# A change to a kernel

A Trainium2 kernel in Tile. Each change is traced through the code before it is run; then its result is given, and at the end why.

## The inputs

From the reference program:

~~~python
D_MODEL = 1024
BATCH = 1
SEQ = 256
DEPTH = 2
GRID_W = 64
CTX_LEN = 256
MIX_WIDTH = D_MODEL
GLA_WIDTH = MIX_WIDTH // 2
GLA_HEADS = 4
GLA_DV = GLA_WIDTH // GLA_HEADS
GLA_DK = GLA_DV // 2
GLA_KDIM = GLA_HEADS * GLA_DK
GLA_GATE_RANK = 16
GLA_GATE_NORM = 16.0
GLA_CHUNK = 64
NA_WIDTH = MIX_WIDTH - GLA_WIDTH
NA_HEADS = 8
NA_DH = NA_WIDTH // NA_HEADS
NA_WIN_H = 8
NA_WIN_W = 16
ROPE_BASE = 10000.0
D_FF = 11 * D_MODEL // 4
N_EXPERTS = 8
TOP_K = 2
D_FF_EXPERT = 7 * D_MODEL // 2
N_DENSE = (DEPTH + 1) // 2
N_MOE = DEPTH // 2
EPS = 1e-6
PROJ_SIZES = (GLA_KDIM, GLA_KDIM, GLA_WIDTH, GLA_WIDTH, 2 * GLA_GATE_RANK, NA_WIDTH, NA_WIDTH, NA_WIDTH)
PROJ_TOTAL = 2 * GLA_KDIM + 2 * GLA_WIDTH + 2 * GLA_GATE_RANK + 3 * NA_WIDTH
kernel_name = "hybrid_gla_natten_moe_dit"
_drawn_inputs = setup_inputs
def setup_inputs(seed: int = 0) -> dict:
    key = jax.random.key(seed)
    ks = jax.random.split(key, 24)
    nrm = lambda k, shape, scale: jax.random.normal(k, shape, jnp.float32) * scale
    D = D_MODEL
    return {
        "x": nrm(ks[0], (BATCH, SEQ, D), 1.0),
        "c": nrm(ks[1], (BATCH, D), 1.0),
        "ctx": nrm(ks[2], (BATCH, CTX_LEN, D), 1.0),
        "c_ctx": nrm(ks[3], (D,), 1.0),
        "w_ada": nrm(ks[4], (DEPTH, D, 6 * D), 0.5 * D ** -0.5),
        "b_ada": nrm(ks[5], (DEPTH, 6 * D), 0.02),
        "g_pre_mix": 1.0 + nrm(ks[6], (DEPTH, D), 0.02),
        "g_post_mix": 1.0 + nrm(ks[7], (DEPTH, D), 0.02),
        "g_pre_ffn": 1.0 + nrm(ks[8], (DEPTH, D), 0.02),
        "g_post_ffn": 1.0 + nrm(ks[9], (DEPTH, D), 0.02),
        "w_in": nrm(ks[10], (DEPTH, D, PROJ_TOTAL), D ** -0.5),
        "gla_w_gate": nrm(ks[11], (DEPTH, 2, GLA_GATE_RANK, GLA_KDIM), GLA_GATE_RANK ** -0.5),
        "gla_b_gate": nrm(ks[12], (DEPTH, 2, GLA_KDIM), 0.1),
        "gla_g_norm": 1.0 + nrm(ks[13], (DEPTH, GLA_DV), 0.02),
        "na_rpb": nrm(ks[14], (DEPTH, NA_HEADS, 2 * NA_WIN_H - 1, 2 * NA_WIN_W - 1), 0.1),
        "w_out": nrm(ks[15], (DEPTH, MIX_WIDTH, D), MIX_WIDTH ** -0.5),
        "ffn_w_gate": nrm(ks[16], (N_DENSE, D, D_FF), D ** -0.5),
        "ffn_w_up": nrm(ks[17], (N_DENSE, D, D_FF), D ** -0.5),
        "ffn_w_down": nrm(ks[18], (N_DENSE, D_FF, D), D_FF ** -0.5),
        "moe_w_router": nrm(ks[19], (N_MOE, D, N_EXPERTS), D ** -0.5),
        "moe_w_gate": nrm(ks[20], (N_MOE, N_EXPERTS, D, D_FF_EXPERT), D ** -0.5),
        "moe_w_up": nrm(ks[21], (N_MOE, N_EXPERTS, D, D_FF_EXPERT), D ** -0.5),
        "moe_w_down": nrm(ks[22], (N_MOE, N_EXPERTS, D_FF_EXPERT, D), D_FF_EXPERT ** -0.5),
    }
def setup_inputs(seed=0):
    import zlib
    import numpy as np
    out = dict(_drawn_inputs(seed))
    spreads = {}
    factors = {'g_post_mix': 2.848, 'na_rpb': 8.0, 'g_pre_ffn': 2.944, 'g_post_ffn': 8.0}
    for name, (base, spread) in spreads.items():
        noise = np.random.default_rng([zlib.crc32(name.encode()), seed]).standard_normal(out[name].shape)
        drawn = base * np.exp(spread * noise) if base else spread * noise
        out[name] = __import__('jax').numpy.asarray(drawn.astype(out[name].dtype))
    for name, factor in factors.items():
        out[name] = (out[name] * factor).astype(out[name].dtype)
    return out
~~~

## The kernel

This version passes the check below. Parts that the changes do not touch are left out, as marked.

~~~python
from contextlib import ExitStack
import numpy as np
import concourse.bass as bass
import concourse.tile as tile
from concourse import mybir
from concourse._compat import with_exitstack
F32 = mybir.dt.float32
F32R = mybir.dt.float32r
I32 = mybir.dt.int32
AF = mybir.ActivationFunctionType
ALU = mybir.AluOpType
AX = mybir.AxisListType
P = 128
D = 1024
KD = D // P
NT = 512
EPS = 1e-6
# ... lines 18 to 23 stand in the diff
    same = (s // 64) == (c // 64)
    groups = {}
    def put(group, name, a):
        g = groups.setdefault(group, ([], {}))
        at = sum(x.shape[1] for x in g[0])
        a = np.asarray(a, np.float32)
        g[1][name] = (at, a.shape[1])
        g[0].append(a)
    put("base", "ident", np.eye(P))
    sel = np.zeros((P, 2))
    sel[i % 32 == 0, 0] = 1.0
    sel[i % 32 == 1, 1] = 1.0
    put("base", "sel", sel)
# ... lines 37 to 48 left out
    cos, sin = np.zeros((P, 256)), np.zeros((P, 256))
    for d in range(P):
        ang = (row if d % 64 < 32 else col) * inv[d % 16]
        cos[d], sin[d] = np.cos(ang), np.sin(ang)
    put("mix", "cos", cos)
    put("mix", "sin", sin)
    for nm, le, ref in (("F", s <= c, 32), ("B", s >= c, 31)):
        r = (c // 64) * 64 + ref
        le_ref = (s <= r) if nm == "F" else (s >= r)
        put("gla", "T" + nm, np.concatenate([(same & le) * 1.0 - (same & le_ref) * 1.0, (same & le) * 1.0], 1) / 16.0)
        put("gla", "R" + nm, (same & ~le) / 16.0)
    cq = i % 64
    lo = np.clip(cq - 8, 0, 48)[:, None]
# ... lines 62 to 75 stand in the diff
    NRAW, NSPL = 5, 3
    def sbuf(**kw):
        return tc.tile_pool(reuse_waits="tile", **kw)
    pers = ctx.enter_context(sbuf(name="pers", bufs=1))
    wp = ctx.enter_context(sbuf(name="wp", bufs=1))
    dp = ctx.enter_context(sbuf(name="dp", bufs=1, space=bass.MemoryType.DRAM))
# ... lines 82 to 85 left out
    def urgent(fn):
# ... lines 87 to 90 left out
    def banks_of(wide, halves=False):
# ... lines 92 to 102 left out
    def ps():
        w, n = bank_pool[-1]
        if n is None:
            return w.tile([P, 1024], F32, tag="psw", name="psw")[:, 0:512]
        return n.tile([P, 512], F32, tag="ps", name="ps")
# ... lines 108 to 111 left out
    def load_consts(pool, group, later=False):
        arr, where = CONSTS[group]
        t = pool.tile([P, arr.shape[1]], F32, name="cst_" + group)
        def load():
            nc.sync.dma_start(t, A["c_" + group])
        if not later:
            load()
        def get(name, lo=0, n=None):
            o, w = where[name]
            return t[:, o + lo:o + (w if n is None else lo + n)]
        return (get, load) if later else get
    def wraw(src, a, pool=wp, bufs=NRAW):
# ... lines 124 to 142 stand in the diff
                return (self.extra, 1) if k % (NSPL + 1) == 0 else (wp, NSPL)
            pool, units = self.spare
            return (pool, len(units)) if k in units else (wp, NSPL)
# ... lines 146 to 152 stand in the diff
                yield from fn(*self.ready[k])
        def run(self):
            for _ in self.gen():
                pass
    def mm3(o, lr, ll, rr, rl, start, stop):
        nc.tensor.matmul(o, lr, rr, start=start, stop=False)
        nc.tensor.matmul(o, lr, rl, start=False, stop=False)
        nc.tensor.matmul(o, ll, rr, start=False, stop=stop)
    def kview(w, u, cols, rows=256):
        return w[u * rows:(u + 1) * rows, cols].rearrange("(k p) c -> p k c", p=P)
    def weave(main, filler, each):
        due = 0.0
        for i, _ in enumerate(main):
# ... lines 166 to 169 left out
        for _ in filler:
# ... lines 171 to 177 left out
        for _ in range(n):
# ... lines 179 to 196 left out
    class Right:
        def __init__(self, name):
            self.held = sbuf(name=name, bufs=1, side="right")
            self.pool = self.held.__enter__()
# ... lines 201 to 214 left out
    nc.vector.tensor_copy(selbc, B_("sel").unsqueeze(2).to_broadcast([P, 2, P]))
    HR = pers.tile([P, KD, NT], F32R, name="HR")
    HL = pers.tile([P, KD, NT], F32R, name="HL")
# ... lines 218 to 222 left out
    silu = pers.tile([P, KD, 2], F32, name="silu")
    nc.scalar.activation(silu, cond, AF.Exp, scale=-1.0)
# ... lines 225 to 231 left out
    def build_rel(l):
        src = A["rpb"]
# ... lines 234 to 238 left out
    def ada_rows(l, j, split=False):
        acc = ps()
        w = A["w_ada"][l]
        for half in range(2):
# ... lines 243 to 248 left out
        rows = ad.pool.tile([P, 512], F32, tag="adarows", bufs=2, name="adarows")
# ... lines 250 to 264 left out
        late = None
# ... lines 266 to 274 left out
    def ada_scale(l, which, k=slice(0, KD)):
        if (l, which) not in scales:
            scales[l, which] = pers.tile([P, KD, 2], F32, name=f"sc{l}{which}")
        sc = scales[l, which]
        base = 24 * which + 8
# ... lines 280 to 284 left out
    def gtb():
        return pers.tile([P, D], F32, tag="gtb", bufs=2, name="gtb")
# ... lines 287 to 314 left out
        nc.scalar.activation(xn, x, AF.Copy, scale=y)
# ... lines 316 to 359 left out
            def fn(wr, wl):
                yield from part(u, wr, wl, 0, NT)
                if u == nb - 1:
                    end()
            return fn
        return [(srcs[u], job(u)) for u in range(nb)]
    def halves_jobs(specs, between, mid=()):
        parts = [proj_T(*sp) for sp in specs]
        held = []
        def job(i, u):
            def fn(wr, wl):
                held.append((i, u, wr, wl))
                yield from parts[i][1](u, wr, wl, 0, 256)
                next(between, None)
                if i == len(parts) - 1 and u == len(parts[i][0]) - 1:
                    yield from between
                    yield from mid
                    for i2, u2, wr2, wl2 in held:
                        yield from parts[i2][1](u2, wr2, wl2, 256, NT)
                        if u2 == len(parts[i2][0]) - 1:
                            parts[i2][2]()
            return fn
        return [(src, job(i, u)) for i, p_ in enumerate(parts) for u, src in enumerate(p_[0])]
    def proj_tok_jobs(w, c0, tts, lhs, nk, after, tail=0):
        banks = {}
        nu = nk // 2
        held = {}
        def mms(u, wr, wl, tt):
            for k2 in range(2):
                kk = 2 * u + k2
                s = slice(k2 * 512, (k2 + 1) * 512)
                lr, ll = lhs(kk, slice(tt * P, (tt + 1) * P))
                mm3(banks[tt], lr, ll, wr[:, s], wl[:, s], kk == 0, kk == nk - 1)
        def job(u):
            def fn(wr, wl):
                if not banks:
                    banks.update({tt: ps() for tt in tts})
                if u < nu - tail:
                    for tt in tts:
                        mms(u, wr, wl, tt)
                        yield
                else:
                    held[u] = (wr, wl)
                if u == nu - 1:
                    for tt in tts:
                        for v in sorted(held):
                            mms(v, *held[v], tt)
                            yield
                        after(tt, banks[tt])
                        yield
            return fn
        return [((kview(w, u, slice(c0, c0 + 512)), 2), job(u)) for u in range(nu)]
    def wide_jobs(w, tts, lhs, nk, after, tail, begin=None, apart=False):
        banks, held = {}, {}
        def mms(kk, wr, wl, tt, parts):
            lr, ll = parts
            t = slice(tt * P, (tt + 1) * P)
            for a_, b_ in ((lr, wr), (lr, wl), (ll, wr)):
                for half in range(2):
                    c = slice(half * 512, (half + 1) * 512)
                    o = banks[tt][half] if apart else banks[tt][:, c]
                    nc.tensor.matmul(o, a_[:, t], b_[:, c], start=kk == 0 and b_ is wr and a_ is lr,
                                     stop=kk == nk - 1 and a_ is ll)
# ... lines 423 to 464 left out
        st = {}
# ... lines 466 to 568 left out
                    nc.tensor.matmul(pe[:, 0:256], W("R" + nm), g[i], start=i == 0, stop=i == 1)
# ... lines 570 to 591 left out
                E = gc.tile([P, 2, 256], F32, tag="E", bufs=2, name="E")
# ... lines 593 to 799 left out
            sums = mx.tile([P, arr.shape[1]], F32R, name="sums")
# ... lines 801 to 805 left out
                raw = wp.tile([P, 1024], F32, tag="raw", bufs=NRAW, name="raw")
# ... lines 807 to 883 left out
    class Out:
        def __init__(self, l):
            self.l = l
            qtts = [0, 1, 2, 3] if l == 0 else [0, 1]
            self.stream = Stream(wide_jobs(A["w_out"][l], qtts, lambda kk: (HR[:, kk, :], HL[:, kk, :]), KD,
                                           lambda *a: self.after(*a), tail=KD, begin=lambda: self.begin(), apart=l == 1))
# ... lines 890 to 895 left out
        def run(self, after, begin=log_tables):
# ... lines 897 to 901 left out
            return [self.pool.tile([P, D], F32, tag="wl", bufs=KD - NSPL, name="hs") for _ in range(2)]
    NF = FF // P
    class Dense:
        def __init__(self, *first):
            wg, wu = A["ffn_w_gate"][0], A["ffn_w_up"][0]
# ... lines 907 to 912 left out
            def both(f0):
                def after(banks):
                    for b in range(2):
                        hid = self.hid[f0 + b]
# ... lines 917 to 922 left out
        def run(self, t4, fill, gt, nxt, wx, early):
            hid, own = self.hid, range(2, 10)
            with sbuf(name="ff", bufs=1) as ff:
                hid += [None if f in own else ff.tile([P, NT], F32, name=f"hid{f}") for f in range(NF)]
                with banks_of(0):
# ... lines 928 to 930 left out
                    for f in own:
                        hid[f] = right.pool.tile([P, NT], F32, name=f"hid{f}")
                    weave(self.body.gen(), fill, 1)
                log_tables()
                with banks_of(4), sbuf(name="fd", bufs=1) as fd:
                    def hid_lhs(f):
# ... lines 937 to 942 left out
                        lo = fd.tile([P, NT], F32R, tag="hidl", bufs=4, name="hidl")
# ... lines 944 to 946 left out
                    Stream(wide_jobs(A["ffn_w_down"][0], [0, 1, 2, 3], hid_lhs, NF, post(t4, gt, nxt), tail=4),
                           spare=(fd, range(18, 20))).run()
    NFB = FFE // 512
    class Router:
        def __init__(self, mo, mg, M, sc, sh):
            self.mo, self.mg, self.M = mo, mg, M
            wro = mo.tile([P, KD, NE], F32, name="wro")
            nc.sync.dma_start(wro, A["w_router"])
            self.wsc = mo.tile([P, KD, 32], F32, name="wsc")
            nc.gpsimd.memset(self.wsc, 0.0)
            nc.vector.tensor_tensor(out=self.wsc[:, :, 0:NE], in0=wro, in1=sc[:, :, 0:1].to_broadcast([P, KD, NE]), op=ALU.mult)
            nc.vector.tensor_tensor(out=wro, in0=wro, in1=sh[:, :, 0:1].to_broadcast([P, KD, NE]), op=ALU.mult)
            wsh = mo.tile([P, NE], F32, name="wsh")
# ... lines 960 to 973 stand in the diff
            self.ss = self.mo.tile([P, 1], F32, tag="n_ss", bufs=2, name="n_ss")
            nc.scalar.activation(junk, xs[tt], AF.Square, accum_out=self.ss)
        def norm_y(self, tt):
            self.y.append(rstd_of(self.mo, self.ss, 1, 1.0 / D))
        def rows_hi(self, pool, tt):
            r = pool.tile([P, D], F32R, name=f"xr{tt}")
            lo = pool.tile([P, D], F32R, name=f"xl{tt}")
            nc.scalar.activation(r, xs[tt], AF.Copy, scale=self.y[tt])
            self.x.append((r, lo))
        def rows_lo(self, tt, c=slice(0, D)):
            r, lo = self.x[tt]
            nc.vector.scalar_tensor_tensor(out=lo[:, c], in0=xs[tt][:, c], scalar=self.y[tt], in1=r.bitcast(F32)[:, c],
                                           op0=ALU.mult, op1=ALU.subtract)
        def turn(self, tt):
            self.pts = []
            for half in range(2):
                pt = ps()
                for d in range(4):
                    k = 4 * half + d
                    nc.tensor.transpose(pt[:, d * P:(d + 1) * P], xs[tt][:, k * P:(k + 1) * P], ident)
                self.pts.append(pt)
        def turned(self, on_act=()):
            for half, pt in enumerate(self.pts):
                o, pv = self.xT[:, 4 * half:4 * half + 4, :], pt.rearrange("p (k t) -> p k t", k=4)
# ... lines 998 to 1016 left out
        def best(self, tt):
            mo, pt = self.mo, self.pt
            lg = mo.tile([P, NE], F32, name=f"lg{tt}")
            nc.vector.scalar_tensor_tensor(out=lg, in0=pt[:, 0:NE], scalar=self.y[tt], in1=self.cst, op0=ALU.mult, op1=ALU.add)
            m = mo.tile([P, 8], F32, name=f"m{tt}")
            ix = mo.tile([P, 8], mybir.dt.uint32, name=f"ix{tt}")
            nc.vector.max(m, lg)
            nc.vector.max_index(ix, m, lg)
            self.m_ix = m, ix
        def choose(self, tt):
            mo, (m, ix) = self.mo, self.m_ix
            eq = mo.tile([P, 2, NE], F32, name=f"eq{tt}")
            nc.vector.tensor_tensor(out=eq, in0=self.M("iota", 0, NE).unsqueeze(1).to_broadcast([P, 2, NE]),
                                    in1=ix[:, 0:2].unsqueeze(2).to_broadcast([P, 2, NE]), op=ALU.is_equal)
# ... lines 1031 to 1053 stand in the diff
                w1 = mo.tile([P, 1], F32, name=f"w1{tt}")
# ... lines 1055 to 1092 stand in the diff
                             start=start, stop=stop, skip_group_check=True)
        def picked(self, pg, p, d):
            at = self.region(2 * p).start
            o = (slice(None), d, slice(at, at + 256))
            sc, sh = self.sc[:, d, 0:1], self.sh[:, d, 0:1]
# ... lines 1098 to 1105 stand in the diff
                for tt in range(2):
                    o = (2 * i + tt) * P
                    nc.tensor.transpose(pt[:, o:o + P], self.G[tt][:, i, :].bitcast(F32), ident)
            gt = self.ml.tile([P, 2, 256], F32R, tag="GT", bufs=2, name="GT")
            nc.scalar.activation(gt.rearrange("p a t -> p (a t)"), pt, AF.Copy)
            self.GT[2 * p], self.GT[2 * p + 1] = gt[:, 0, :], gt[:, 1, :]
        def acc(self, d):
            return self.acc8[d // 4 * 2 + d % 2][:, (d // 2 % 2) * 256:(d // 2 % 2 + 1) * 256]
        def first(self, tt, ds, part):
            if tt == 0 and part == 0:
                for i in (0, 1):
                    self.acc8[ds[0] // 2 + i] = ps_half()
            for d in ds:
                self.pick(self.acc(d), d, tt, part, tt == 0 and part == 0 and d % 4 < 2, tt == 1 and part == 1)
        def first_picked(self, places):
            at = self.region(0).start
            hs = [t.rearrange("p (d t) -> p d t", d=4)[:, 2 * j:2 * j + 2, :] for t in places for j in range(2)]
            def mod(q):
                for d in (2 * q, 2 * q + 1):
                    sc, sh = self.sc[:, d, 0:1], self.sh[:, d, 0:1]
# ... lines 1126 to 1151 left out
        def jobs(self):
            out = []
            for e in range(NE):
                js = self.expert(e)
                for i, (src, fn) in enumerate(js):
                    out.append((src, self.with_side(fn, e, i)))
# ... lines 1158 to 1168 stand in the diff
                if e % 2 == 1 and e + 1 < NE:
                    if i == GATHER_UNIT:
                        self.filler = self.gather(e // 2 + 1)
# ... lines 1172 to 1195 stand in the diff
                hid = st.pop((fb, "hid"))
                pt = ps()
# ... lines 1198 to 1203 stand in the diff
                    log_tables()
                nc.vector.tensor_tensor(out=tl, in0=pt, in1=tr.bitcast(F32), op=ALU.subtract)
                st[fb, "t"] = (tr, tl)
            def dn(fb, j):
                def fn(wr, wl):
                    if fb == 0 and j == 0:
                        st["y"] = [ps(), ps()]
                    tr, tl = st[fb, "t"]
# ... lines 1212 to 1240 stand in the diff
            for half in range(2):
                c = slice(half * 512, (half + 1) * 512)
# ... lines 1243 to 1260 stand in the diff
            else:
                self.late = late
    def moe(gt_mix, gt_out, out_w):
        sc, sh = scsh[-1]
        acc = xs[2:4]
        ad.close()
        rm = Right("rm")
        with sbuf(name="mo", bufs=1) as mo:
# ... lines 1269 to 1277 stand in the diff
                    nc.scalar.preload_act_table_set("natural_log_exp_and_others")
                    st.load(first)
                    st.prime(1)
                def side():
                    for _ in range(3):
                        yield
                    R.turn(0)
                    R.turned((1,))
                    R.norm_y(0)
                    st.prime(3)
# ... lines 1288 to 1301 left out
                def post1(tt, bank):
# ... lines 1303 to 1334 left out
                    E.one_hot(0, (1,))
                    R.rows_lo(1, slice(0, 512))
                    R.rows_lo(1, slice(512, D))
                    for h in range(2):
                        for part in range(2):
                            for q in (2 * h, 2 * h + 1):
                                E.first(1, (2 * q, 2 * q + 1), part)
                    E.first_picked(out_w.places())
                    st.prime(4)
                with banks_of(2, halves=True):
                    with order:
                        out_w.run(post1, begin)
# ... lines 1347 to 1354 stand in the diff
                        E.ml = held.enter_context(sbuf(name="ml", bufs=1))
                    E.make_room = make_room
                    with held, tc.manual_schedule():
                        by_hand.append(1)
                        st.run()
                        by_hand.clear()
            with banks_of(0), sbuf(name="fin", bufs=1) as fin:
                rm.close()
                u = [fin.tile([P, D], F32, name=f"f_u{tt}") for tt in range(2)]
                ss = [fin.tile([P, 1], F32, name=f"f_ss{tt}") for tt in range(2)]
                def squares():
                    for tt in range(2):
                        nc.scalar.activation(HL[:, 2 * tt:2 * tt + 2, :].rearrange("p a t -> p (a t)"), acc[tt], AF.Square,
                                             accum_out=ss[tt])
# ... lines 1369 to 1384 stand in the diff
                    squares()
                with tc.manual_schedule():
                    y = [rstd_of(mo, ss[0], 1, 1.0 / D)]
                    for tt in range(2):
                        for half in range(2):
                            if tt == 0 and half == 1:
                                y.append(rstd_of(mo, ss[1], 1, 1.0 / D))
                            c = slice(half * 512, (half + 1) * 512)
                            nc.vector.scalar_tensor_tensor(out=xs[tt][:, c], in0=u[tt][:, c], scalar=y[tt], in1=xs[tt][:, c],
                                                           op0=ALU.mult, op1=ALU.add)
                            nc.sync.dma_start(out[tt * P:(tt + 1) * P, c], xs[tt][:, c])
    class Next:
        def __init__(self, sc_sh, in_place=False):
            self.sc_sh, self.held, self.in_place = sc_sh, [], in_place
# ... lines 1399 to 1402 left out
        def turn(self, pool, h=None):
            if h is None:
                t = pool.tile([P, KD, P], F32, tag="t4", name="n_h")
                h = [t[:, 0:4, :], t[:, 4:8, :]]
            norm_T(h, *self.held.pop(0), *self.sc_sh)
        def late(self, pool, halves=None):
# ... lines 1409 to 1413 left out
    def start(sp, xT, srcs, part, end):
        raws, acc, ss = {}, {}, []
# ... lines 1416 to 1418 left out
                raws[q, u] = raw = (sp if u % 2 else wp).tile([P, 1024], F32, tag="raw", bufs=4 if u % 2 else NRAW, name="raw")
# ... lines 1420 to 1422 left out
        def ada_mm(q, u):
            if u == 0:
                acc[q] = ps()
            for k2 in range(2):
                kk = 2 * u + k2
# ... lines 1428 to 1430 left out
        def ada_copy(q):
            acc[q, 0] = ad.pool.tile([P, 512], F32, tag="adarows", bufs=2, name="adarows")
            nc.scalar.activation(acc[q, 0], acc[q], AF.Copy)
        def ada_turn(q):
            pc = ps()
# ... lines 1436 to 1449 left out
        def turn(tt):
            for d4 in range(2):
                pt = ps()
                for e in range(4):
                    nc.tensor.transpose(pt[:, e * P:(e + 1) * P], xs[tt][:, (4 * d4 + e) * P:(4 * d4 + e + 1) * P], ident)
                o, i_ = xT[d4][:, :, tt * P:(tt + 1) * P], pt.rearrange("p (d t) -> p d t", d=4)
                if d4:
                    nc.scalar.activation(o, i_, AF.Copy)
                else:
                    nc.vector.tensor_copy(o, i_)
        def modulate(q):
            sc, sh = ada_scale(0, 0, slice(2 * q, 2 * q + 2))
# ... lines 1462 to 1473 left out
            wr = wp.tile([P, 1024], F32R, tag="wr", bufs=NSPL, name="wr")
            wl = wp.tile([P, 1024], F32R, tag="wl", bufs=NSPL, name="wl")
# ... lines 1476 to 1534 left out
        nx = Next(Lazy())
# ... lines 1536 to 1542 left out
        nx = Next(Lazy(), in_place=True)
# ... lines 1544 to 1609 left out
~~~

## The check

Each version is built for the chip and then run in the instruction-level simulator with its race detector on. The run must end, and the outputs must be finite and agree with the reference within bounds. A version can fail by a data race, a semaphore race, a deadlock, NaN or inf, wrong values, a read of memory that it has not written, or a refusal by the build. The simulator fills memory that was never written with NaN and refuses most reads of bytes that still belong to an earlier tile. Tile gives a tile its slot at its first write; tiles of one tag take their slots in the order in which the code first writes them, while other ready work may be reordered; a deadlock over slots is found when the kernel is built. The race detector takes semaphore waits and drains, with what follows from them, as order. Queue order serves between TensorE's matmuls and transposes, except in the row-tile case below; on another engine it does not order a compute instruction's write after an earlier compute instruction's read, whatever the distance. It also counts as data races, when nothing orders them, two engines on one PSUM bank and 32-partition quadrant, reads included; two matmuls from different row tiles of one tiling mode into one bank and quadrant; and two Pool instructions in which different Q7 cores both read or both write the same 16 partitions, the cores being counted from each operand's start partition. A wait on an engine's compute instruction covers its earlier compute instructions. Most reads of SBUF or PSUM bytes last written under another tensor's name are refused, padding included.

## Change 1, to the kernel above

~~~diff
--- before.py
+++ after.py
@@ -18,6 +18,9 @@
 FF = 2816
 FFE = 3584
 NE = 8
+FIXED = 2
+RANKS = 3, 0, 4, 1, 5, 2
+HALF = 64
 def make_consts():
     i = np.arange(P)
     s, c = i[:, None], i[None, :]
@@ -62,14 +65,16 @@
     ck = np.arange(64)[None, :]
     put("mix", "namask", np.where((ck >= lo) & (ck < lo + 16), 0.0, -1e30))
     put("moe", "tri", s < c)
-    put("moe", "ones", np.ones((P, P)))
     put("moe", "iota", np.repeat(i[None, :], P, 0))
     put("moe", "fold", (s % 32) == np.arange(NE)[None, :])
+    put("moe", "want", np.repeat(np.array([RANKS]), P, 0))
     return {k: (np.ascontiguousarray(np.concatenate(g[0], 1)), g[1]) for k, g in groups.items()}
 CONSTS = make_consts()
 AHEAD = 3
 ROOM_UNIT, GATHER_UNIT = 72, 32
-HID_UNIT, LAST_HID_UNIT = 2, -3
+POOL_COLS = 256
+IDS_UNIT = 16
+RING = 5
 @with_exitstack
 def kernel_body(ctx: ExitStack, tc: tile.TileContext, A: dict, out: bass.AP):
     nc = tc.nc
@@ -124,19 +129,24 @@
         raw = pool.tile([P, 1024], F32, tag="raw", bufs=bufs, name="raw") if bufs else pool
         nc.sync.dma_start(raw.rearrange("p (a b) -> p a b", a=a), src)
         return raw
-    def wunit(raw, pool, bufs):
+    def wunit(raw, pool, bufs, shared=0):
         wr = pool.tile([P, 1024], F32R, tag="wr", bufs=bufs, name="wr")
         wl = pool.tile([P, 1024], F32R, tag="wl", bufs=bufs, name="wl")
         nc.scalar.activation(wr, raw, AF.Copy)
-        nc.vector.tensor_tensor(out=wl, in0=raw, in1=wr.bitcast(F32), op=ALU.subtract)
+        n = 1024 - shared
+        nc.vector.tensor_tensor(out=wl[:, 0:n], in0=raw[:, 0:n], in1=wr.bitcast(F32)[:, 0:n], op=ALU.subtract)
+        if shared:
+            nc.gpsimd.tensor_tensor(out=wl[:, n:1024], in0=raw[:, n:1024], in1=wr.bitcast(F32)[:, n:1024], op=ALU.subtract)
         return wr, wl
     class Stream:
         def __init__(self, jobs, ahead=1, spare=(None, ()), extra=None):
             self.jobs, self.raw, self.ready, self.ahead, self.spare, self.extra = jobs, {}, {}, ahead, spare, extra
             self.ring = [(wp, NRAW)]
+            self.shared = lambda k: 0
         def load(self, n):
             for k in range(len(self.raw), min(n, len(self.jobs))):
-                self.raw[k] = wraw(*self.jobs[k][0], *self.ring[0])
+                src, a = self.jobs[k][0]
+                self.raw[k] = wraw(src() if callable(src) else src, a, *self.ring[0])
                 self.ring.append(self.ring.pop(0))
         def split_at(self, k):
             if self.extra:
@@ -146,7 +156,7 @@
         def prime(self, n):
             self.load(n)
             for k in range(len(self.ready), min(n, len(self.jobs))):
-                self.ready[k] = wunit(self.raw[k], *self.split_at(k))
+                self.ready[k] = wunit(self.raw[k], *self.split_at(k), self.shared(k))
         def gen(self):
             for k, (_, fn) in enumerate(self.jobs):
                 self.prime(k + 1 + self.ahead)
@@ -960,14 +970,19 @@
             nc.vector.tensor_reduce(out=wsh, in_=wro.rearrange("p k e -> p e k"), axis=AX.X, op=ALU.add)
             self.wsh = wsh
             self.ones = mo.tile([P, P], F32R, name="onesr")
-            nc.vector.tensor_copy(self.ones, M("ones"))
+            nc.vector.tensor_scalar(out=self.ones, in0=M("iota"), scalar1=0.0, scalar2=1.0, op0=ALU.mult, op1=ALU.add)
             self.tri = mo.tile([P, P], F32R, name="trir")
             nc.vector.tensor_copy(self.tri, M("tri"))
-            self.y, self.x, self.tops, self.sel, self.pos, self.wsel = [], [], [], [], [], []
+            self.y, self.x, self.tops, self.sel_r = [], [], [], []
+            self.Q = mo.tile([P, 7, NE], F32, name="Q")
+            self.pos, self.sel, self.wsel = ([self.Q[:, 2 * i + tt, :] for tt in range(2)] for i in range(3))
+            nc.gpsimd.tensor_copy(self.Q[:, 6, :], M("iota", 0, NE))
+            self.base = mo.tile([P, NE], F32, name="base")
+            nc.gpsimd.memset(self.base, float(P))
             self.xT = xs[3].rearrange("p (k t) -> p k t", k=KD)
         def shift_part(self):
             pc = ps()
-            nc.tensor.matmul(pc[:, 0:NE], self.M("ones"), self.wsh, start=True, stop=True)
+            nc.tensor.matmul(pc[:, 0:NE], self.ones.bitcast(F32), self.wsh, start=True, stop=True)
             self.cst = self.mo.tile([P, NE], F32, name="cst")
             nc.vector.tensor_copy(self.cst, pc[:, 0:NE])
         def norm_sq(self, tt, junk):
@@ -1031,23 +1046,22 @@
             oh1 = eq[:, 0, :]
             s = mo.tile([P, NE], F32R, name=f"sel{tt}")
             nc.vector.tensor_tensor(out=s, in0=oh1, in1=eq[:, 1, :], op=ALU.add)
-            self.sel.append(s)
+            self.sel_r.append(s)
+            nc.gpsimd.tensor_copy(self.sel[tt], s.bitcast(F32))
             self.tops.append((m, oh1))
         def place_sum(self, tt):
             self.pp = ps()
             if tt == 1:
-                nc.tensor.matmul(self.pp[:, 0:NE], self.ones, self.sel[0], start=True, stop=False)
-            nc.tensor.matmul(self.pp[:, 0:NE], self.tri, self.sel[tt], start=tt == 0, stop=True)
+                nc.tensor.matmul(self.pp[:, 0:NE], self.ones, self.sel_r[0], start=True, stop=False)
+            nc.tensor.matmul(self.pp[:, 0:NE], self.tri, self.sel_r[tt], start=tt == 0, stop=True)
         def place(self, tt):
-            po = self.mo.tile([P, NE], F32, name=f"pos{tt}")
-            nc.vector.tensor_copy(po, self.pp[:, 0:NE])
-            self.pos.append(po)
+            nc.vector.tensor_copy(self.pos[tt], self.pp[:, 0:NE])
         def weights(self):
             mo = self.mo
             for tt, (m, oh1) in enumerate(self.tops):
                 oh2 = mo.tile([P, NE], F32, name=f"oh2{tt}")
                 pin = keep_order
-                pin(nc.vector.tensor_tensor(out=oh2, in0=self.sel[tt].bitcast(F32), in1=oh1, op=ALU.subtract))
+                pin(nc.vector.tensor_tensor(out=oh2, in0=self.sel[tt], in1=oh1, op=ALU.subtract))
                 w2 = mo.tile([P, 1], F32, name=f"w2{tt}")
                 pin(nc.vector.tensor_tensor(out=w2, in0=m[:, 1:2], in1=m[:, 0:1], op=ALU.subtract))
                 nc.scalar.activation(w2, w2, AF.Exp)
@@ -1055,38 +1069,72 @@
                 nc.vector.tensor_scalar(out=w1, in0=w2, scalar1=1.0, scalar2=None, op0=ALU.add)
                 nc.vector.reciprocal(out=w1, in_=w1)
                 nc.vector.tensor_tensor(out=w2, in0=w2, in1=w1, op=ALU.mult)
-                ws = mo.tile([P, NE], F32, name=f"wsel{tt}")
+                ws = self.wsel[tt]
                 nc.vector.tensor_scalar(out=ws, in0=oh2, scalar1=w2, scalar2=None, op0=ALU.mult)
                 nc.vector.scalar_tensor_tensor(out=ws, in0=oh1, scalar=w1, in1=ws, op0=ALU.mult, op1=ALU.add)
-                self.wsel.append(ws)
             pc = ps()
             for tt in range(2):
-                nc.tensor.matmul(pc[:, 0:NE], self.ones, self.sel[tt], start=tt == 0, stop=tt == 1)
+                nc.tensor.matmul(pc[:, 0:NE], self.ones, self.sel_r[tt], start=tt == 0, stop=tt == 1)
+            self.count = mo.tile([P, NE], F32, name="count")
+            nc.vector.tensor_copy(self.count, pc[:, 0:NE])
+        def rank(self, pool):
+            mo, n = self.mo, NE - FIXED
+            key = mo.tile([P, NE], F32, name="key")
+            nc.vector.scalar_tensor_tensor(out=key, in0=self.count, scalar=float(NE), in1=self.Q[:, 6, :], op0=ALU.mult, op1=ALU.subtract)
+            key = key[:, FIXED:NE]
+            def scratch():
+                return pool.tile([P, 256], F32, tag="hg", bufs=2, name="hg")
+            at = scratch()[:, 0:n * n].rearrange("p (a b) -> p a b", a=n)
+            nc.vector.tensor_tensor(out=at, in0=key.unsqueeze(1).to_broadcast([P, n, n]),
+                                    in1=key.unsqueeze(2).to_broadcast([P, n, n]), op=ALU.is_gt)
+            rank = mo.tile([P, n], F32, name="rank")
+            nc.vector.tensor_reduce(out=rank, in_=at, axis=AX.X, op=ALU.add)
+            nc.vector.tensor_tensor(out=at, in0=rank.unsqueeze(1).to_broadcast([P, n, n]),
+                                    in1=self.M("want").unsqueeze(2).to_broadcast([P, n, n]), op=ALU.is_equal)
+            self.T = mo.tile([P, 7, NE], F32, name="T")
+            t = scratch()[:, 0:7 * n * n].rearrange("p (q a b) -> p q a b", q=7, a=n)
+            nc.vector.tensor_tensor(out=t, in0=self.Q[:, :, FIXED:NE].unsqueeze(2).to_broadcast([P, 7, n, n]),
+                                    in1=at.unsqueeze(1).to_broadcast([P, 7, n, n]), op=ALU.mult)
+            nc.vector.tensor_reduce(out=self.T[:, :, FIXED:NE], in_=t, axis=AX.X, op=ALU.add)
+            self.ids = mo.tile([P, n], I32, name="ids")
+            nc.vector.tensor_copy(self.ids, self.T[:, 6, FIXED:NE])
+            b = self.base[:, FIXED:NE]
+            nc.vector.tensor_scalar(out=b, in0=rank, scalar1=2.5, scalar2=-float(P - HALF), op0=ALU.is_gt, op1=ALU.mult)
+            nc.vector.tensor_scalar(out=b, in0=b, scalar1=float(P), scalar2=None, op0=ALU.add)
+            over = mo.tile([P, NE], F32, name="over")
+            nc.vector.tensor_tensor(out=over, in0=self.count, in1=self.base, op=ALU.subtract)
             cm = mo.tile([P, 1], F32, name="cm")
-            nc.vector.tensor_reduce(out=cm, in_=pc[:, 0:NE], axis=AX.X, op=ALU.max)
+            nc.vector.tensor_reduce(out=cm, in_=over, axis=AX.X, op=ALU.max)
+            nc.vector.tensor_scalar(out=cm, in0=cm, scalar1=512.0, scalar2=None, op0=ALU.add)
             self.most = mo.tile([P, 1], I32, name="most")
             nc.vector.tensor_copy(self.most, cm)
+        def table(self, p, tt):
+            t = self.Q if p < FIXED else self.T
+            return [t[:, 2 * i + tt, p:p + 1] for i in range(3)]
     class Experts:
-        def __init__(self, R, base, sc, sh, acc):
-            self.R, self.base, self.sc, self.sh, self.sums = R, base, sc, sh, acc
-            self.G, self.GT, self.acc8, self.late, self.filler = {}, {}, {}, None, None
+        def __init__(self, R, rest, sc, sh, acc):
+            self.R, self.rest, self.sc, self.sh, self.sums = R, rest, sc, sh, acc
+            self.G, self.GT, self.acc8, self.late, self.filler, self.todo = {}, {}, {}, None, None, []
+        def small(self, e):
+            return not self.rest and e >= FIXED and e % 2 == 0
+        def of(self, e, tt):
+            return self.R.table(e if not self.rest else 0, tt) if not self.rest else \
+                [self.rest_pos[tt][:, e:e + 1], self.R.sel[tt][:, e:e + 1], self.R.wsel[tt][:, e:e + 1]]
         def region(self, e):
             at = ((e // 2 + 1) % 2) * 256 + (e % 2) * P
             return slice(at, at + P)
         def one_hot(self, p, tts=(0, 1)):
-            R, mg, base = self.R, self.R.mg, self.base
-            io = R.M("iota")
+            R, mg = self.R, self.R.mg
             for tt in tts:
-                pos = R.pos[tt]
-                if base:
-                    pos = mg.tile([P, NE], F32, tag="pos2", bufs=2, name="pos2")
-                    nc.vector.tensor_scalar(out=pos, in0=R.pos[tt], scalar1=-float(base), scalar2=None, op0=ALU.add)
                 G = mg.tile([P, 2, P], F32R, tag=f"G{tt}", bufs=2, name=f"G{tt}")
                 for i in range(2):
                     e = 2 * p + i
+                    pos, sel, _ = self.of(e, tt)
+                    io, o = R.M("iota"), G[:, i, :]
+                    if self.small(e):
+                        io, o = io[:, 0:HALF].unsqueeze(1).to_broadcast([P, 2, HALF]), o.rearrange("p (a s) -> p a s", a=2)
                     eng, pin = (nc.gpsimd if tt else nc.vector, keep_order) if p else (nc.vector, lambda ins: ins)
-                    pin(eng.tensor_scalar(out=G[:, i, :], in0=io, scalar1=pos[:, e:e + 1],
-                                          scalar2=R.sel[tt].bitcast(F32)[:, e:e + 1], op0=ALU.is_equal, op1=ALU.mult))
+                    pin(eng.tensor_scalar(out=o, in0=io, scalar1=pos, scalar2=sel, op0=ALU.is_equal, op1=ALU.mult))
                 self.G[tt] = G
         def pick(self, pg, d, tt, part, start, stop):
             nc.tensor.matmul(pg, self.R.x[tt][part][:, d * P:(d + 1) * P], self.G[tt].rearrange("p e s -> p (e s)"),
@@ -1098,8 +1146,14 @@
             nc.scalar.activation(HR[o], pg, AF.Identity, scale=sc, bias=sh)
             h = self.ml.tile([P, 256], F32, tag="hg", bufs=2, name="hg")
             nc.vector.tensor_scalar(out=h, in0=pg, scalar1=sc, scalar2=sh, op0=ALU.mult, op1=ALU.add)
-            eng = nc.gpsimd if d % 2 else nc.vector
-            eng.tensor_tensor(out=HL[o], in0=h, in1=HR[o].bitcast(F32), op=ALU.subtract)
+            engs = nc.gpsimd, nc.vector
+            if not self.small(2 * p):
+                engs[d % 2].tensor_tensor(out=HL[o], in0=h, in1=HR[o].bitcast(F32), op=ALU.subtract)
+                return
+            mid = slice(at + HALF, at + P)
+            engs[d % 2].tensor_tensor(out=HR[:, d, mid], in0=h[:, HALF:P], in1=HR[:, d, at:at + HALF].bitcast(F32), op=ALU.subtract)
+            o = (slice(None), d, slice(at + P, at + 256))
+            engs[1 - d % 2].tensor_tensor(out=HL[o], in0=h[:, P:256], in1=HR[o].bitcast(F32), op=ALU.subtract)
         def places(self, p):
             pt = ps()
             for i in range(2):
@@ -1158,11 +1212,18 @@
             return out
         def with_side(self, fn, e, i):
             def g(wr, wl):
+                step = self.todo.pop(0) if self.todo else None
                 yield from fn(wr, wl)
-                if e == 0 and i == ROOM_UNIT and self.base == 0:
+                if step:
+                    step()
+                if not self.rest and e == 0 and i == ROOM_UNIT:
                     self.make_room()
                     self.places(0)
                     self.R.weights()
+                    self.R.rank(self.ml)
+                if not self.rest and e == 1 and i == IDS_UNIT:
+                    self.ids = [nc.values_load(self.R.ids[0:1, p:p + 1], engines=[mybir.EngineType.SP], min_val=0, max_val=NE - 1)
+                                for p in range(NE - FIXED)]
                 if i == 1 and self.late is not None:
                     self.late()
                     self.late = None
@@ -1172,24 +1233,78 @@
                     if i >= GATHER_UNIT and i % 4 == 0:
                         next(self.filler, None)
             return g
+        def weight(self, name, e, rows, cols):
+            w = A[name]
+            if self.rest or e < FIXED:
+                return w[0, e:e + 1, rows, cols]
+            return lambda: w[0, bass.ds(self.ids[e - FIXED], 1), rows, cols]
         def expert(self, e):
-            wg, wu, wd = A["moe_w_gate"][0, e], A["moe_w_up"][0, e], A["moe_w_down"][0, e]
-            slot = self.region(e)
+            slot, small = self.region(e), self.small(e)
             st = {}
-            def gu(fb, which, u):
+            def mms(o, hi, lo, r, l, start, stop):
+                if small:
+                    nc.tensor.matmul(o, hi, r, start=start, stop=False)
+                    nc.tensor.matmul(o, hi, l, start=False, stop=stop)
+                else:
+                    mm3(o, hi, lo, r, l, start, stop)
+            def halves(bank, out):
+                t = self.mw.tile([P, 512], F32, tag="hid", bufs=2, name="hid")
+                return [lambda: nc.scalar.activation(t[0:HALF, :], bank[HALF:P, :], AF.Copy),
+                        lambda: nc.vector.tensor_tensor(out=t[0:HALF, :] if out is None else out, in0=bank[0:HALF, :],
+                                                        in1=t[0:HALF, :], op=ALU.add)], t
+            def gate_done(fbs):
+                if not small:
+                    for fb in fbs:
+                        st[fb, "hid"] = hid = self.mw.tile([P, 512], F32, tag="hid", bufs=2, name="hid")
+                        nc.scalar.activation(hid, st.pop((fb, 0)), AF.Silu)
+                    return
+                a = []
+                for fb in fbs:
+                    st[fb, "hid"] = h = self.mw.tile([P, 512], F32, tag="tl", bufs=2, name="hz")
+                    a.append(halves(st.pop((fb, 0)), h[0:HALF, :])[0])
+                def silu(fb):
+                    h = st[fb, "hid"][0:HALF, :]
+                    nc.scalar.activation(h, h, AF.Silu)
+                a[0][0]()
+                if len(a) > 1:
+                    self.todo += [lambda: (a[0][1](), a[1][0]()), lambda: (a[1][1](), silu(fbs[0])), lambda: silu(fbs[1])]
+                else:
+                    self.todo += [a[0][1], lambda: silu(fbs[0])]
+            def turns(fbs):
+                for fb in fbs:
+                    at = 3 + 2 * fb if fb < 2 else 4 + 4 * (fb % 2)
+                    self.todo += [None] * (at - len(self.todo)) + [lambda fb=fb: turn(fb)]
+            def up_done(fbs):
+                if not small:
+                    def mul(fb):
+                        hid = st[fb, "hid"]
+                        nc.vector.tensor_tensor(out=hid, in0=hid, in1=st.pop((fb, 1)), op=ALU.mult)
+                    mul(fbs[0])
+                    if len(fbs) > 1:
+                        self.todo.append(lambda: mul(fbs[1]))
+                    turns(fbs)
+                    return
+                a = [halves(st.pop((fb, 1)), None) for fb in fbs]
+                def mul(n):
+                    h = st[fbs[n], "hid"][0:HALF, :]
+                    nc.gpsimd.tensor_tensor(out=h, in0=h, in1=a[n][1][0:HALF, :], op=ALU.mult)
+                a[0][0][0]()
+                if len(a) > 1:
+                    self.todo += [lambda: (a[0][0][1](), a[1][0][0]()), lambda: (a[1][0][1](), mul(0)), lambda: mul(1)]
+                else:
+                    self.todo += [a[0][0][1], lambda: mul(0)]
+                turns(fbs)
+            def gu(fbs, which, u, n):
                 def fn(wr, wl):
-                    if u == 0:
-                        st[fb, which] = ps()
-                    b = st[fb, which]
-                    for k2 in range(2):
-                        kk = 2 * u + k2
-                        s = slice(k2 * 512, (k2 + 1) * 512)
-                        mm3(b, HR[:, kk, slot], HL[:, kk, slot], wr[:, s], wl[:, s], kk == 0, kk == KD - 1)
-                    if which == 1 and u == 3:
-                        hid = self.mw.tile([P, 512], F32, tag="hid", bufs=2, name="hid")
-                        nc.scalar.activation(hid, st.pop((fb, 0)), AF.Silu)
-                        nc.vector.tensor_tensor(out=hid, in0=hid, in1=st.pop((fb, 1)), op=ALU.mult)
-                        st[fb, "hid"] = hid
+                    for b, fb in enumerate(fbs):
+                        if u == 0:
+                            st[fb, which] = ps()
+                        for k2 in range(2 // len(fbs)):
+                            kk = u * 2 // len(fbs) + k2
+                            s = slice((b + k2) * 512, (b + k2 + 1) * 512)
+                            mms(st[fb, which], HR[:, kk, slot], HL[:, kk, slot], wr[:, s], wl[:, s], kk == 0, kk == KD - 1)
+                    if u == n - 1:
+                        (up_done if which else gate_done)(fbs)
                     yield
                 return fn
             def turn(fb):
@@ -1198,6 +1313,13 @@
                 for j in range(4):
                     nc.tensor.transpose(pt[:, j * P:(j + 1) * P], hid[:, j * P:(j + 1) * P], ident)
                 tr = self.mw.tile([P, 512], F32R, tag="tr", bufs=2, name="tr")
+                if small:
+                    hi, lo = (tr.rearrange("p (j a s) -> p j a s", j=4, a=2)[:, :, a, :] for a in range(2))
+                    pv = pt.rearrange("p (j t) -> p j t", j=4)[:, :, 0:HALF]
+                    nc.scalar.activation(hi, pv, AF.Copy)
+                    nc.vector.tensor_tensor(out=lo, in0=pv, in1=hi.bitcast(F32), op=ALU.subtract)
+                    st[fb, "t"] = (tr, tr)
+                    return
                 tl = self.mw.tile([P, 512], F32R, tag="tl", bufs=2, name="tl")
                 nc.scalar.activation(tr, pt, AF.Copy)
                 if e == NE - 1 and fb == NFB - 1:
@@ -1212,29 +1334,33 @@
                     s = slice(j * P, (j + 1) * P)
                     for half in range(2):
                         c = slice(half * 512, (half + 1) * 512)
-                        mm3(st["y"][half], tr[:, s], tl[:, s], wr[:, c], wl[:, c], fb == 0 and j == 0, fb == NFB - 1 and j == 3)
+                        mms(st["y"][half], tr[:, s], tl[:, s], wr[:, c], wl[:, c], fb == 0 and j == 0, fb == NFB - 1 and j == 3)
                     if fb == NFB - 1 and j == 3:
                         self.scatter(e, st["y"])
                     yield
                 return fn
-            def with_turn(fn, fb):
-                def g(wr, wl):
-                    yield from fn(wr, wl)
-                    turn(fb)
-                return g
-            def gate_up(fb):
-                cols = slice(fb * 512, (fb + 1) * 512)
-                return [((kview(w, u, cols), 2), gu(fb, i, u)) for i, w in enumerate((wg, wu)) for u in range(4)]
-            def down(fb):
-                return [((wd[fb * 512 + j * P:fb * 512 + (j + 1) * P, :].unsqueeze(1), 1), dn(fb, j)) for j in range(4)]
-            jobs = gate_up(0)
-            for fb in range(1, NFB):
-                nx = gate_up(fb)
-                nx[HID_UNIT] = (nx[HID_UNIT][0], with_turn(nx[HID_UNIT][1], fb - 1))
-                jobs += nx
-                jobs += down(fb - 1)
-            jobs[LAST_HID_UNIT] = (jobs[LAST_HID_UNIT][0], with_turn(jobs[LAST_HID_UNIT][1], NFB - 1))
-            return jobs + down(NFB - 1)
+            def gate_up(fbs):
+                cols = slice(fbs[0] * 512, (fbs[-1] + 1) * 512)
+                a = 2 // len(fbs)
+                n = KD // a
+                out = []
+                for i, name in enumerate(("moe_w_gate", "moe_w_up")):
+                    for u in range(n):
+                        src = self.weight(name, e, slice(u * a * P, (u + 1) * a * P), cols)
+                        out.append(((self.seen(src, a), a), gu(fbs, i, u, n)))
+                return out
+            def down(fbs):
+                return [((self.seen(self.weight("moe_w_down", e, slice(fb * 512 + j * P, fb * 512 + (j + 1) * P), slice(0, D)), 1), 1),
+                         dn(fb, j)) for fb in fbs for j in range(4)]
+            groups = [range(f, min(f + 2, NFB)) for f in range(0, NFB, 2)]
+            jobs = gate_up(groups[0])
+            for g, h in zip(groups, groups[1:]):
+                jobs += gate_up(h) + down(g)
+            return jobs + down(groups[-1])
+        def seen(self, src, a):
+            def view(ap):
+                return ap.rearrange("o (k p) c -> p (o k) c", p=P)
+            return (lambda: view(src())) if callable(src) else view(src)
         def scatter(self, e, ys):
             yr = self.ml.tile([P, D], F32R, tag="yr", name="yr")
             yl = self.ml.tile([P, D], F32R, tag="yl", name="yl")
@@ -1243,18 +1369,18 @@
                 nc.scalar.activation(yr[:, c], ys[half], AF.Copy)
                 nc.vector.tensor_tensor(out=yl[:, c], in0=ys[half], in1=yr[:, c].bitcast(F32), op=ALU.subtract)
             def late():
-                GT, wsel, acc = self.GT[e], self.R.wsel, self.sums
+                GT, acc = self.GT[e], self.sums
                 for tt in range(2):
+                    wsel = self.of(e, tt)[2]
                     for half in range(2):
                         c = slice(half * 512, (half + 1) * 512)
                         pa = ps()
                         nc.tensor.matmul(pa, GT[:, tt * P:(tt + 1) * P], yr[:, c], start=True, stop=False)
                         nc.tensor.matmul(pa, GT[:, tt * P:(tt + 1) * P], yl[:, c], start=False, stop=True)
-                        if e == 0 and self.base == 0:
-                            nc.vector.tensor_scalar(out=acc[tt][:, c], in0=pa, scalar1=wsel[tt][:, e:e + 1], scalar2=None,
-                                                    op0=ALU.mult)
+                        if e == 0 and not self.rest:
+                            nc.vector.tensor_scalar(out=acc[tt][:, c], in0=pa, scalar1=wsel, scalar2=None, op0=ALU.mult)
                         else:
-                            nc.vector.scalar_tensor_tensor(out=acc[tt][:, c], in0=pa, scalar=wsel[tt][:, e:e + 1],
+                            nc.vector.scalar_tensor_tensor(out=acc[tt][:, c], in0=pa, scalar=wsel,
                                                            in1=acc[tt][:, c], op0=ALU.mult, op1=ALU.add)
             if e == NE - 1:
                 late()
@@ -1269,9 +1395,10 @@
             M = load_consts(mo, "moe")
             with sbuf(name="mg", bufs=1) as mg:
                 R = Router(mo, mg, M, sc, sh)
-                E = Experts(R, 0, sc, sh, acc)
+                E = Experts(R, False, sc, sh, acc)
                 st = Stream(E.jobs(), ahead=AHEAD, extra=rm.pool)
                 st.ring = [(wp, NRAW)] * NRAW + [(rm.pool, 6)] * 6
+                st.shared = lambda k: POOL_COLS if k >= AHEAD + 1 else 0
                 order = tc.manual_schedule()
                 first = len(st.ring)
                 def begin():
@@ -1347,8 +1474,8 @@
                 with banks_of(0), sbuf(name="rm3", bufs=1) as rm3, sbuf(name="mw", bufs=1) as mw:
                     E.mw, held, rm4 = mw, ExitStack(), sbuf(name="rm4", bufs=1)
                     some = [(rm4.__enter__(), 3)] * 3 + [(t, 0) for t in acc]
-                    st.ring = [(rm3, 5)] * 5 + some + [(gtb(), 0)] + st.ring
-                    st.load(first + 11)
+                    st.ring = [(rm3, RING)] * RING + some + [(gtb(), 0)] + st.ring
+                    st.load(first + RING + 6)
                     def make_room():
                         rm4.__exit__(None, None, None)
                         st.ring = [p for p in st.ring if p not in some]
@@ -1369,16 +1496,19 @@
                         (nc.gpsimd if tt else nc.vector).tensor_tensor(out=u[tt], in0=acc[tt], in1=gt_out[0], op=ALU.mult)
                 with tc.manual_schedule():
                     squares()
-                most = nc.values_load(R.most[0:1, 0:1], min_val=0, max_val=256)
-                with tc.If(most > P):
+                most = nc.values_load(R.most[0:1, 0:1], min_val=0, max_val=1024)
+                with tc.If(most > 512):
                     with sbuf(name="mg2", bufs=1) as mg, sbuf(name="mw2", bufs=1) as mw:
                         R.mg = mg
                         R.x = []
                         for tt in range(2):
                             R.rows_hi(mg, tt)
                             R.rows_lo(tt)
-                        E = Experts(R, P, sc, sh, acc)
+                        E = Experts(R, True, sc, sh, acc)
                         E.mw = E.ml = mw
+                        E.rest_pos = [mw.tile([P, NE], F32, name=f"rest{tt}") for tt in range(2)]
+                        for tt in range(2):
+                            nc.vector.tensor_tensor(out=E.rest_pos[tt], in0=R.pos[tt], in1=R.base, op=ALU.subtract)
                         for _ in E.gather(0):
                             pass
                         Stream(E.jobs()).run()
~~~

### Trace

1. Hunks in order.
 - Constants: `FIXED`, `RANKS`, `HALF`, `POOL_COLS`, `IDS_UNIT`, `RING`; the const "ones" becomes "want", [128, 6].
 - `wunit`: the last `shared` columns of `wl` move to GpSimd; `Stream.load` may call a lazy source.
 - Router: `Q`, `T`, `base`, `count`, `ids`, with `rank` sorting experts 2 to 7 through tag "hg".
 - Experts: `small`, `of`, duplicated one-hot `G`, and a packed `HR` in `picked`.
 - `with_side`: a `todo` list, and `values_load` of ids on SP.
 - `expert`: block pairs; tags "hid", "tl", "tr" and the ps banks are used in a new order; partition halves 0:64 and 64:128 appear.
 - Scatter, `moe`: wsel through `of`, threshold 512, rest positions.

2. `wunit`. With `shared` 256, VectorE writes `wl[:, 0:768]` and GpSimd writes 768:1024. All operands are SBUF, which GpSimd may touch, and the two column ranges are disjoint. The matmuls read a `wl` tile that both writers filled; Tile tracks both. Closed.

3. Ranking. `at[a,b] = key[b] > key[a]`, so rank 0 is the largest count. `key = 8*count - iota` has no ties, since ids differ by less than 8. `want` = 3,0,4,1,5,2 puts ranks 3, 4, 5 at places 2, 4, 6, exactly those for which `small` holds (e even, at least 2). `base` becomes 64 where rank > 2.5, else 128. Scratch needs 7·6·6 = 252 columns of 256; `at` and `t` are two "hg" tiles with two slots. `over + 512` is compared with 512, the same test as count > base. The arithmetic agrees.

4. Lazy ids. Could an e=2 weight be loaded before `self.ids` exists? `IDS_UNIT` is job 84+16 = 100 and e=2 starts at job 168. `prime(k + 1 + self.ahead)` at job 100 has reached 104; the initial load reached `first` + 11. `R.ids` is written in `rank` after job 72. Closed by the job numbers.

5. The `todo` timetable, large expert. Group (0,1): gate jobs 0–7, up jobs 8–15. `up_done` at 15 queues `mul(1)` for job 16, turn 0 at index 3 (job 19) and turn 1 at index 5 (job 21). Group (2,3) runs its gate in 16–23, so new "hid" tiles come at 23, after both turns. Down of 0 and 1 is jobs 32–39. Turn 2 is index 4 after job 31, so job 36; `dn(0, 3)` ended at 35, so the third "tr" has a free slot. Turn 3 lands at job 40, after `dn(1, 3)` at 39. The last group is fb 6 alone: gate 64–67, up 68–71, turn 6 at 76, down 80–83. That is 84 jobs, so `ROOM_UNIT` 72 is still inside. The list is empty whenever `gate_done` or `up_done` appends (turns at 21, 40, 64, 76). No slot cycle appears.

6. PSUM count at job 36: two `y` banks, one turn bank, perhaps gather banks in lines left out. The live gate and up banks were consumed by 32. Room remains for the printed users.

7. Small packing. In `picked`, `HR[o]` receives 256 columns; then `mid` = at+64..at+128 gets `h[:, 64:128]` minus `HR` at at..at+64. `G` holds the same one-hot twice, so both halves of `h` are equal and the slot becomes hi|lo. The overwrite follows ACT's write to the same bytes; Tile orders it. A matmul therefore gives hi·w on rows 0–63 and lo·w on rows 64–127. Scatter through a twice-filled `GT` sums the two halves. The numbers are sound.

8. `halves`: `nc.scalar.activation(t[0:HALF, :], bank[HALF:P, :], AF.Copy)` reads rows 64–127 and writes rows 0–63 of `t`; VectorE then adds `bank[0:HALF, :]` and `t[0:HALF, :]`. VectorE has one PSUM input, which the Trainium skill's PSUM page permits, and the add depends on `t`, so ACT and VectorE do not read the bank together. Closed.

9. Who writes the hidden tile that `turn` reads? For a small expert `st[fb, "hid"] = h = self.mw.tile([P, 512], F32, tag="tl", bufs=2, name="hz")`. Its writers:
 - the gate add with `out` = `h[0:HALF, :]`;
 - `silu`: `h = st[fb, "hid"][0:HALF, :]`, in place;
 - `mul`: `h = st[fbs[n], "hid"][0:HALF, :]`, in place on GpSimd.

 All three stop at partition 63. The reader is unchanged: `hid = st.pop((fb, "hid"))`, then `nc.tensor.transpose(pt[:, j * P:(j + 1) * P], hid[:, j * P:(j + 1) * P], ident)`. That takes all 128 partitions.

10. Is there any write of rows 64–127 under the name hz? No printed line has one: no memset on hz, and the temporary `t` is another tag. The slot's earlier occupants under tag "tl" are e=1's `tl` tiles, written on all 128 partitions by `nc.vector.tensor_tensor(out=tl, ...)`. So at e=2, fb 0, job 19, the transposes read rows 64–127 that last held `tl`. Later `pv` keeps only columns 0:HALF; but the transposes still read those rows, and the check refuses that read whatever its effect on the values.

11. Does something fail before job 19 of e=2? Experts 0 and 1 take the large path, with step 5's order and full-tile writes. `one_hot(1)` reads `T`, written in `rank` at e=0 job 72; `late` for e=0 reads `Q` wsel, also written at job 72. The build sees legal shapes: [P, 2, 64] outputs, and `bass.ds` with a register on a DRAM axis. The SBUF growth is a few small tiles: `Q` and `T` at 224 bytes each against removed per-token tiles and the 512-byte "ones".

12. Rest branch: `small` is false there, `rest_pos` is written before `gather(0)`, and ids are not used. It adds no earlier failure.

13. Weighing: the scheduling, ranking and packing hold on the printed lines. The full-height transpose of a tile written only on partitions 0–63 is met on every schedule, at the first small expert. Forecast: a refused read of bytes still belonging to an earlier tile.

Verdict before the run: it reads memory that it has not written, or goes out of bounds (chance of passing: 6 in 100).

### Result

The version passed the check. It also gave the right result on a Trainium2 chip.

## Why change 1 passed

A near version deadlocked:

~~~text
DeadlockException: Deadlock detected!
Tile tr_8729 (needed by I-8731, InstActivation from kernel.py::1318) is waiting for a slot of tag 'tr' (without tag= or offset=, a tile's tag is its name) of pool 'mw' (bufs=2); all of that tag's slots are held by tr_8493, tr_8694.
Tile raw_9035 (needed by I-9036, InstDMACopy from kernel.py::130) is waiting for a slot of tag 'raw' (without tag= or offset=, a tile's tag is its name) of pool 'rm4' (bufs=3); all of that tag's slots are held by raw_8733, raw_8746, raw_9013.
If the tiles on a line above must be live at the same time, raise bufs= for their tag or give some of them another tag.
  line 1730, in kernel: with tile.TileContext(nc) as tc:
~~~

From that version to this one (the hunks that bear on the fault; 4 others are left out):

~~~diff
--- before.py
+++ after.py
@@ -74,5 +74,5 @@
 ROOM_UNIT, GATHER_UNIT = 72, 32
 POOL_COLS = 256
-HID_UNIT, IDS_UNIT = 2, 16
+IDS_UNIT = 16
 RING = 5
 @with_exitstack
@@ -1268,4 +1271,8 @@
                 else:
                     self.todo += [a[0][1], lambda: silu(fbs[0])]
+            def turns(fbs):
+                for fb in fbs:
+                    at = 3 + 2 * fb if fb < 2 else 4 + 4 * (fb % 2)
+                    self.todo += [None] * (at - len(self.todo)) + [lambda fb=fb: turn(fb)]
             def up_done(fbs):
                 if not small:
@@ -1274,7 +1281,7 @@
                         nc.vector.tensor_tensor(out=hid, in0=hid, in1=st.pop((fb, 1)), op=ALU.mult)
                     mul(fbs[0])
-                    self.todo += [(lambda: mul(fbs[1])) if len(fbs) > 1 else None] + [None] * (HID_UNIT - 2)
-                    for fb in fbs:
-                        self.todo += [lambda fb=fb: turn(fb), None]
+                    if len(fbs) > 1:
+                        self.todo.append(lambda: mul(fbs[1]))
+                    turns(fbs)
                     return
                 a = [halves(st.pop((fb, 1)), None) for fb in fbs]
~~~

The riskiest place is when `turn` takes a new "tr" tile: the tag has `bufs=2`, and `dn` reads each tile for four jobs. Here `turns` spaces them with `at = 3 + 2 * fb if fb < 2 else 4 + 4 * (fb % 2)`. Group (2,3) ends its up jobs at 31, so turn 2 lands after job 36 and turn 3 after job 40. The last readers of the earlier tiles, `dn(0, 3)` and `dn(1, 3)`, are jobs 35 and 39.

The near version queued `turn(fb), None` with `HID_UNIT` 2, so these turns came after jobs 33 and 35. Its message names `tr_8729` waiting while `tr_8493` and `tr_8694` hold both slots. Likely these are blocks 3, 1 and 2 of expert 0: pool `rm4` exists only until job 72. Turn 2 could still proceed, since weights were split through job 36. Turn 3 needed `dn(1, 3)`, job 39, whose weights were split only through job 38 before job 35. The split of job 39 is issued on ScalarE behind the waiting activation, and the order is manual: a cycle.

That a slot comes at first write is stated under the check; that it is freed only after the last reader is read from the held slots in the message. The deadlock gave no program; this version also ran correctly on the chip.

The trace in hindsight. Step 10 went wrong, and step 13 and the verdict rest on it. It took the transposes of `hid[:, j * P:(j + 1) * P]` as a certain refusal because `hz` is written only on `h[0:HALF, :]`. The reading of rows 64 to 127 is real: no printed line writes them under that name. Yet the simulator did not refuse it. The stated rule says only that most reads of bytes last written under another name are refused, so this read can be one of the exceptions; why it is one is not shown by any run.

What the printed code does show is that those rows do no damage to values. They hold finite `tl` data from the same tag, and `pv` keeps `[:, :, 0:HALF]`, as step 10 itself noted.

Step 5 reached the place that decides and its printed job numbers recount correctly, but it named turn 5 only by its job, 64, left out turn 4, after job 60, and did not set them against their readers, `dn(2, 3)` at 59 and `dn(3, 3)` at 63. It closed on reader order without noting that the next weight split queues on ScalarE.

To carry over. When a manually ordered kernel moves the first write of a double-buffered tile, check that its old slot's last reader needs nothing issued later on the writer's engine, including weight splits still to come.
